# A change to a kernel

A Trainium2 kernel in raw Bass. Each change is traced through the code before it is run; then its result is given, and at the end why.

## The inputs

From the reference program:

~~~python
D_MODEL = 1024
BATCH = 1
SEQ = 512
DEPTH = 1
N_META = 16
CONV_WIDTH = 3
D_CONV = D_MODEL
CONV_GROUPS = 16
SB_HEAD_DIM = 64
SB_HEADS = 16
D_ATTN = SB_HEADS * SB_HEAD_DIM
N_BRANCH = 2
D_IN = 3 * D_CONV + 3 * D_ATTN + N_BRANCH * D_MODEL
D_FF = 2816
Q_BLOCK = 128
RMS_EPS = 1e-6
CHUNK = 64
SSM_WIDTH = 1024
SSM_GROUP = 16
SSM_GROUPS = SSM_WIDTH // SSM_GROUP
SSM_STATE = 64
DT_MIN = 1e-3
DT_MAX = 1e-1
MLA_HEADS = 16
QK_NOPE = 64
QK_ROPE = 32
V_HEAD = 64
Q_LORA = 256
KV_LORA = 256
MLA_WIDTH = MLA_HEADS * V_HEAD
ROPE_BASE = 10000.0
EPS = 1e-6
IN_SPLITS = (SSM_WIDTH, SSM_WIDTH, Q_LORA, KV_LORA, QK_ROPE, MLA_WIDTH, D_MODEL, D_MODEL)
IN_WIDTH = sum(IN_SPLITS)
_drawn_inputs = setup_inputs
def setup_inputs(seed=0):
    out = dict(first_inputs(seed))
    for name, value in second_inputs(seed + 1).items():
        if name != "x":
            out[name + "_2"] = value
    return out
def setup_inputs(seed=0):
    import zlib
    import numpy as np
    out = dict(_drawn_inputs(seed))
    spreads = {}
    factors = {'b_gate': 8.0,
     'b_ada_2': 6.686,
     'g_pre_2': 8.0,
     'ssm_log_dt_2': 34.12,
     'ssm_a_re_2': 64.0,
     'ssm_a_im_2': 24.296,
     'ssm_b_re_2': 36.664,
     'ssm_b_im_2': 37.4,
     'ssm_c_re_2': 35.4,
     'ssm_c_im_2': 37.784,
     'b_glu_2': 62.835,
     'g_q_norm_2': 8.0,
     'g_kv_norm_2': 8.0,
     'g_post_2': 50.31}
    for name, (base, spread) in spreads.items():
        noise = np.random.default_rng([zlib.crc32(name.encode()), seed]).standard_normal(out[name].shape)
        drawn = base * np.exp(spread * noise) if base else spread * noise
        out[name] = __import__('jax').numpy.asarray(drawn.astype(out[name].dtype))
    for name, factor in factors.items():
        out[name] = (out[name] * factor).astype(out[name].dtype)
    return out
~~~

## The kernel

This version passes the check below. Parts that the changes do not touch are left out, as marked.

~~~python
from contextlib import ExitStack
import concourse.bass as bass
from concourse import mybir
import numpy as np
F32 = mybir.dt.float32
F32R = mybir.dt.float32r
I32 = mybir.dt.int32
ALU = mybir.AluOpType
ACT = mybir.ActivationFunctionType
AX = mybir.AxisListType
P = 128
D = 1024
DT = D // P
META = 16
SEQ = 512
# ... lines 16 to 22 left out
FT = FF // P
# ... lines 24 to 59 left out
SCORE = 1440
# ... lines 61 to 67 left out
SUB = 8
NC = SEQ // SUB
PAIRS = GROUPS // 2
PT_ = PAIRS // DT
GT = GROUPS // DT
LATT = 256 // P
# ... lines 74 to 135 left out
def build(nc, weights, cond, params, tokens, bmat, cmat, positions, out):
    ctx = ExitStack()
    with ctx:
        def sem(name):
            return ctx.enter_context(nc.semaphore(name))
# ... lines 141 to 147 left out
        U = [40960 + UNIT * k for k in range(9)]
# ... lines 149 to 174 left out
        M1 = M0 + 4 * SCORE + 5120
        CT = sb("CT", [P, L1], M1)
        VT = sb("VT", [P, L1], M1 + 2112)
        CV = sb("CV", [P, L1], M1 + 4224)
        PP = sb("PP", [P, L1 + 2], M1 + 6336)
        RB = sb("RB", [P, 2, L1], M1 + 8480)
        SQ = sb("SQ", [P, 2, L1], M1 + 12704)
        KS = [KS0, sb("KS1", [P, KPAD], M1 + 12704, F32R)]
        M2 = M1 + 16928
        IDENT = sb("IDENT", [P, P], M2)
        ONES = sb("ONES", [P, P], M2 + 512)
        STAGE = sb("STAGE", [P, 2, P], M2 + 1024)
        NTRI = sb("NTRI", [P, P], M2 + 2048, F32R)
        NONE = sb("NONE", [P, P], M2 + 2560, F32R)
        CR = sb("CR", [P, 16], M2 + 3072)
        CHL = sb("CHL", [P, DT, 2], M2 + 3136, F32R)
        MST = sb("MST", [48, P], M2 + 1024)
        NP = params.shape[1]
        RSTD = sb("RSTD", [P, 8], M2 + 3200)
        PRM = sb("PRM", [P, NP], M2 + 3360)
        M3 = -(-(M2 + 3360 + NP * 4) // 32) * 32
        MB = sb("MB", [P, 24], M3)
        GG = sb("GG", [P, 16], M3 + 96)
        LATER = sb("LATER", [P, 432], M1 + 8480)
        GH = sb("GH", [P, 432], M1 + 8480 + 1728, F32R)
# ... lines 200 to 208 left out
        US = sb("US", [P, GROUPS, NC], V[2])
# ... lines 210 to 222 left out
        assert V[8] + 24576 + 4096 <= M2
        GST = sb("GST", [P, S2], M3 + 160)
        SA1 = sb("SA1", [P, L1], M1 + 4224)
# ... lines 226 to 231 left out
        def places(start, end):
            at = [start]
            def place(name, shape, dt=F32):
                size = 4 * int(np.prod(shape[1:]))
                t = sb(name, shape, at[0], dt)
                at[0] += -(-size // 32) * 32
                assert at[0] <= end, name
                return t
            return place, at
        place, at5 = places(V[5], V[6])
        UT = place("UT", [P, 2, SUB, NC])
# ... lines 243 to 248 left out
        assert tables_at + 4 * PAIRS * (4 * 8 + SUB + 1) == M1
        place, _ = places(tables_at, M1)
        WAR_ = place("WAR_", [P, PAIRS, 8])
        WAI = place("WAI", [P, PAIRS, 8])
        WBR = place("WBR", [P, PAIRS, 8])
        WBI = place("WBI", [P, PAIRS, 8])
        PWI = place("PWI", [P, PAIRS, SUB + 1])
        place, _ = places(M3 + 160 + 2048, 212800)
        PWR = place("PWR", [P, PAIRS, SUB + 1])
        MAG, COS, SIN, FR, FI = (place(f"PAR{i}", [P, PAIRS]) for i in range(5))
        place, _ = places(U[4], U[5])
        DTT, LRDT, THETA, TURNS, SINH, ABR, ABI, DEN, PT1, PT2, NUM = (place(f"SM{i}", [P, PAIRS]) for i in range(11))
        TS = place("TS", [P, 2, 4 * PAIRS])
        BM = place("BM", [P, 2, PAIRS, GP])
        C1 = place("C1", [P, PAIRS, GP])
        C2 = place("C2", [P, PAIRS, GP])
        BQ = [place(f"BQ{x}", [P, PAIRS, GP]) for x in range(2)]
        place, _ = places(U[5], U[3] + FT * SEQ * 4)
        RVR = place("RVR", [P, PAIRS, SUB])
        RVI = place("RVI", [P, PAIRS, SUB])
        BQR = [place(f"BQR{k}", [P, PT_, GP, SUB]) for k in range(2)]
        BQI = [place(f"BQI{k}", [P, PT_, GP, SUB]) for k in range(2)]
        BQ_ALIVE = (U[4] - U[3]) // (SEQ * 4)
        assert BQ_ALIVE == 8
        place, _ = places(M1 + 8480, M1 + 8480 + 4 * L1)
        TURN = [place(f"TURN{i}", [P, PAIRS]) for i in range(4)]
# ... lines 275 to 280 stand in the diff
        K1 = place("K1", [P, PT_, SUB + 1, GP])
        K2 = place("K2", [P, PT_, SUB + 1, GP])
        CQR = place("CQR", [P, PT_, SUB + 1, GP])
        CQI = place("CQI", [P, PT_, SUB + 1, GP])
        place, at6 = places(V[6], tables_at)
        BBR = place("BBR", [P, PAIRS, GP])
        BBI = place("BBI", [P, PAIRS, GP])
        YT = place("YT", [P, SUB, PT_, GP])
        DD = place("DD", [P, GROUPS, GP])
        CPR = [place(f"CPR{k}", [P, PT_, SUB + 1, GP]) for k in range(3)]
        CPI = [place(f"CPI{k}", [P, PT_, SUB + 1, GP]) for k in range(3)]
        GS = place("GS", [GP, GT * P])
# ... lines 293 to 300 stand in the diff
        V2 = place("V2", [P, PT_, NC])
        MT = place("MT", [P, PT_, NC])
        SR = [place(f"SR{k}", [P, PT_, NC + 1]) for k in range(2)]
        SI = [place(f"SI{k}", [P, PT_, NC + 1]) for k in range(2)]
        place, at8 = places(V[2], V[3])
        LQH = place("LQH", [P, LATT * S2], F32R)
        LQL = place("LQL", [P, LATT * S2], F32R)
        LKH = place("LKH", [P, LATT * S2], F32R)
        LKL = place("LKL", [P, LATT * S2], F32R)
        place, at9 = places(V[5], V[6])
        Q2H = [place(f"Q2H{x}", [P, S2], F32R) for x in range(2)]
        Q2L = [place(f"Q2L{x}", [P, S2], F32R) for x in range(2)]
        K2H = [place(f"K2H{x}", [P, S2], F32R) for x in range(2)]
        K2L = [place(f"K2L{x}", [P, S2], F32R) for x in range(2)]
        LATF = sb("LATF", [P, 2 * LATT * S2], V[6])
        place, at10 = places(V[8], M2)
        TAB = place("TAB", [P, S2])
        RO = place("RO", [P, S2])
        POSI = sb("POSI", [P, S2], V[8] + 2048, I32)
        PTH = place("PTH", [P, 4, S2], F32R)
        PTL = place("PTL", [P, 4, S2], F32R)
        V2H = place("V2H", [P, 4 * P], F32R)
        V2L = place("V2L", [P, 4 * P], F32R)
        PB = place("PB", [P, 2, S2])
        VZ = place("VZ", [P, S2])
        MX = place("MX", [P, 8])
        NM = place("NM", [P, 8])
        SU = place("SU", [P, 8])
        RC = place("RC", [P, 8])
        R2 = sb("R2", [P, S2], M2 + 1024)
        mod_dram = nc.dram_tensor("mod_dram", (2, 24 * P), F32).ap()
        u_dram = nc.dram_tensor("u_dram", (D, SUB, NC), F32).ap()
# ... lines 333 to 338 stand in the diff
        Z = nc.alloc_psum_tensor("Z", [P, 1536], F32)
        ZT = nc.alloc_psum_tensor("ZT", [P, 512], F32)
        PTB = [Z[:, 1024:1536], ZT[:]]
        YP = Z[:, 1024:1536]
        JV = [halves(j[:])[:, :, 0:HALF] for j in J]
        JK = [halves(j[:])[:, :, 0:HALFK] for j in J]
        ZC = Z[:, 1024:1032]
        def token_blocks(width):
            n = 4 if width <= SEQ else 6
            return n, width // n
        def spread_out(e, width):
            if width > SEQ:
                return halves(Z[:, 0:1024])[:, :, 0:width // 2]
            return Z[:, 512 * (e % 2):512 * (e % 2) + width]
        g_pre, g_mix, g_pref, g_ffn, b_gate, cw_mix, cw_ffn = (PARAM[k] for k in (
            "g_pre_mix", "g_post_mix", "g_pre_ffn", "g_post_ffn", "b_gate", "conv_w_mix", "conv_w_ffn"))
        (a_bada, a_gpre2, a_gpost2, a_glat, a_bglu, a_are, a_aim, a_ldt, a_d, a_inv, a_sgn) = (PARAM[k] for k in (
            "b_ada", "g_pre_2", "g_post_2", "g_lat", "b_glu", "a_re", "a_im", "log_dt", "ssm_d", "inv_freq", "sign"))
        in_landed = sem("in_landed")
        x_landed = sem("x_landed")
        h_landed = sem("h_landed")
        w_landed = [sem(f"w_landed{s}") for s in range(RAW)]
        w_hi = sem("w_hi")
        w_lo = sem("w_lo")
        job_done = sem("job_done")
# ... lines 364 to 369 left out
        sq_done = sem("sq_done")
# ... lines 371 to 373 left out
        r_spread = sem("r_spread")
        xf_ready = sem("xf_ready")
        xh_ready = sem("xh_ready")
        xl_ready = sem("xl_ready")
# ... lines 378 to 405 left out
        m_lo = sem("m_lo")
        u_copied = sem("u_copied")
        fconv_step = sem("fconv_step")
        gelu_done = sem("gelu_done")
        f_hi = sem("f_hi")
        f_lo = sem("f_lo")
        down_done = sem("down_done")
        stored = sem("stored")
        zeroed_pool = sem("zeroed_pool")
        res_saved = sem("res_saved")
        mat_landed = sem("mat_landed")
        mod_rows = sem("mod_rows")
        mod_turned = sem("mod_turned")
        mod_saved = sem("mod_saved")
        mod_landed = sem("mod_landed")
        setup = sem("setup")
        trig_in = sem("trig_in")
        trig_out = sem("trig_out")
        ut_copied = sem("ut_copied")
        u_stored = [sem(f"u_stored{k}") for k in range(2)]
        us_landed = [sem(f"us_landed{k}") for k in range(2)]
        pool_step = sem("pool_step")
        cm_landed = sem("cm_landed")
        nci_ready = sem("nci_ready")
        cq_ready = sem("cq_ready")
# ... lines 431 to 436 stand in the diff
        bp_landed = [sem(f"bp_landed{k}") for k in range(2)]
        dd_ready = sem("dd_ready")
        pow_ready = sem("pow_ready")
        bt_turned = sem("bt_turned")
        g_done = sem("g_done")
        tk_landed = sem("tk_landed")
        b_done = sem("b_done")
        s_ready = sem("s_ready")
        y_done = sem("y_done")
        tk_zeroed = sem("tk_zeroed")
        tables_ready = sem("tables_ready")
        ygelu = sem("ygelu")
        yt_turned = sem("yt_turned")
        y_half = sem("y_half")
        yg_ready = sem("yg_ready")
        pos_landed = sem("pos_landed")
        pattern = sem("pattern")
        up_done = sem("up_done")
        q_top = sem("q_top")
        rope_ready = sem("rope_ready")
        rope_hi = sem("rope_hi")
        q_ready = sem("q_ready")
        kr_ready = sem("kr_ready")
        k_hi = sem("k_hi")
        kr_hi = sem("kr_hi")
# ... lines 462 to 496 left out
        def _(sp):
# ... lines 498 to 520 left out
            def mix(m):
                for k, row in enumerate((2, 3, 6, 7, 4, 5, 8, 9)):
# ... lines 523 to 531 left out
                s = n % RAW
                sp.wait_ge(w_lo, val(n - RAW + 1))
                sp.dma_start(WR[:, s, :], weights[n]).then_inc(w_landed[s], 16)
            for m in range(DT):
                load_one(N_OUT + 2 + 2 * m)
                load_one(N_OUT + 3 + 2 * m)
                if m == 0:
                    sp.wait_ge(job_done, N_OUT)
                sp.dma_start(H[:, m * L1:(m + 1) * L1], x_view[:, m]).then_inc(h_landed, 16)
                if m == 0:
                    sp.dma_start(BM[:], bmat).then_inc(mat_landed, 16)
                if m == 5:
                    store_mod(2 * D, 4 * P, DT + 1)
            load_weights(N_UP + 2)
            store_mod(2 * D + 4 * P, 4 * P, DT + 2)
            stream(N_UP + 4, N_UP + 8)
            sp.wait_ge(mod_saved, 16 * (DT + 2))
            sp.dma_start(MST[:], mod_dram.rearrange("r (x p) -> (r x) p", p=P)).then_inc(mod_landed, 16)
            stream(N_UP + 8, N_U)
            for m in range(3):
                load_one(N_U + m)
            sp.wait_ge(h_ready, 2 * DT)
            sp.dma_start(res_dram, H[:].rearrange("p (m t) -> p m t", m=DT)[:, :, META:]).then_inc(res_saved, 16)
            def load_cp(m):
                for x, dst in enumerate((CPR[m % 3], CPI[m % 3])):
                    sp.dma_start(dst[:].rearrange("p a i q -> p (a i q)"), cp_dram[m, x]).then_inc(cp_landed[m % 3], 16)
# ... lines 558 to 563 stand in the diff
            def load_us(half):
                for k in range(2):
                    sp.wait_ge(u_stored[k], val(16 * (2 * half + 2)))
                g = slice(half * GROUPS // 2, (half + 1) * GROUPS // 2)
                src = u_dram.rearrange("(g p) j c -> (p j) g c", p=GP)
                sp.dma_start(US[:, g], src[:, g]).then_inc(us_landed[half], 16)
            for m in range(3, DT):
                load_one(N_U + m)
                if m >= 4:
                    store_u(m - 4)
                if m == 4:
                    sp.wait_ge(bb_stored, 32)
                    for x, dst in enumerate((BBR, BBI)):
                        sp.dma_start(dst[:].rearrange("p a q -> p (a q)"), bb_dram[x]).then_inc(bb_landed, 16)
                if m in (5, 6):
                    sp.wait_ge(bq_stored[0], 16 * DT)
                    sp.wait_ge(bq_stored[1], 16 * DT)
                    sp.wait_ge(cq_stored[0], 16 * DT)
                    sp.wait_ge(cq_stored[1], 16 * DT)
                    load_bp(m - 5)
# ... lines 584 to 589 stand in the diff
                load_one(N_SSM + k)
                if k == 0:
                    load_us(0)
                store_u(4 + k)
            def load_kernel(m):
                t = t_turned(m) + 1
                sp.wait_ge(read_out[slot(t)], nth(t) + 1)
                if positive(m - 1):
                    sp.wait_ge(y_done, val(m - 1))
                sp.wait_ge(tk_zeroed, m % 2 + 1)
                src = GS[:].rearrange("p (g n) -> p g n", g=GT)
                for j in range(SUB):
                    sp.dma_start(TK[m % 2][j::SUB, :, j * GP:], src[:, :, 0:P - j * GP]).then_inc(tk_landed, 16)
            load_kernel(0)
            load_us(1)
            for m in range(DT):
                if N_SSM + 4 + m < N_ATT:
                    load_one(N_SSM + 4 + m)
                if m + 2 < DT:
                    sp.wait_ge(bt_turned, m + 1)
                    load_bp(m + 2)
                if m >= 1 and m + 2 < DT:
                    sp.wait_ge(y_done, m)
# ... lines 613 to 618 stand in the diff
            def store_gate(m):
                m = as_lin(m)
                sp.wait_ge(raw_gate, val(2 * m + 1))
                sp.dma_start(gate_dram[cols(m, 1)].rearrange("a p n -> (a p) n"), GST[:]).then_inc(gate_stored, 16)
            def attend(m):
                load_row(N_ATT + 4 * m, ROW_ATT + 2 * m)
                load_row(N_ATT + 4 * m + 1, ROW_ATT + 2 * m + 1)
                if positive(m):
                    store_gate(m - 1)
                load_row(N_ATT + 4 * m + 2, ROW_MERGE + 4 * m)
                load_row(N_ATT + 4 * m + 3, ROW_MERGE + 4 * m + 1)
            repeat(sp, DT, 1, attend)
            def load_gate(m, x):
                sp.dma_start(GSB[x][:], gate_dram[cols(m, 1)].rearrange("a p n -> (a p) n"))\
                  .then_inc(gate_landed[x], 16)
            def glu(m):
                load_row(N_GLU + 2 * m, ROW_GLU + 2 * m)
                load_row(N_GLU + 2 * m + 1, ROW_GLU + 2 * m + 1)
            glu(0)
            store_gate(DT - 1)
            repeat(sp, DT - 1, 1, lambda i: glu(i + 1))
            sp.wait_ge(gate_stored, 16 * DT)
            sp.wait_ge(job_done, N_GLU)
            for x in range(2):
                load_gate(x, x)
# ... lines 644 to 662 left out
        def _(pe):
            def job(n, t, xh, xl, ready=None, before=0, start=0, half=HALF):
# ... lines 665 to 669 left out
                for k in range(8):
                    w = slice(k * P, (k + 1) * P)
                    if ready is not None:
                        pe.wait_ge(ready, before + k + 1)
                    for i, (ws, xs) in enumerate(((WH, xh), (WH, xl), (WL, xh))):
                        for h in range(2):
                            a = k * L1 + start + h * half
                            mm = pe.matmul(o[:, 512 * h:512 * h + half], ws[:, s, w], xs[:, a:a + half],
                                           start=(k == 0 and i == 0), stop=(k == 7 and i == 2))
                mm.then_inc(job_done, 1)
            def real(n, t):
# ... lines 681 to 683 left out
                for k in range(8):
                    w = slice(k * P, (k + 1) * P)
                    for i, (ws, xs) in enumerate(((WH, XH), (WH, XL), (WL, XH))):
                        mm = pe.matmul(J[t % 2][:, 0:SEQ], ws[:, n % SPLIT, w], xs[:, k * L1 + META:(k + 1) * L1],
                                       start=(k == 0 and i == 0), stop=(k == 7 and i == 2))
                mm.then_inc(job_done, 1)
            def ada(n, width, first, last, before):
# ... lines 691 to 697 left out
                for k in range(tiles):
                    for i, ws in enumerate((WH, WL)):
                        mm = pe.matmul(ZT[0:2, 0:width], CHL[:, k0 + k], ws[:, s, k * width:(k + 1) * width],
# ... lines 701 to 722 left out
            def spread(e, width):
# ... lines 724 to 726 left out
                for b in range(n):
                    if width > SEQ:
                        half, at = b // 3, b % 3 * w
                        dst, first = o[:, half, at:at + w], at == 0
                    else:
                        dst, first = o[:, b * w:(b + 1) * w], b == 0
                    mm = pe.matmul(dst, RSTD[0:w, b:b + 1].to_broadcast([w, P]), IDENT[0:w, 0:w],
                                   start=first, stop=True, skip_group_check=True)
                mm.then_inc(r_spread, 1)
# ... lines 736 to 739 left out
            def scores(h):
                h = as_lin(h)
                r = slice(64 * (h % 2), 64 * (h % 2) + 64)
# ... lines 743 to 777 left out
            def values(h, t):
# ... lines 779 to 786 left out
                for kt, a, b, c in parts:
                    half = a // HALF
                    at = 512 * half - HALF * half
                    for vs, ps in ((VH, AH), (VH, AL), (VL, AH)):
                        mm = pe.matmul(o[:, at + a:at + b], vs[:, kt * P:(kt + 1) * P], ps[:, c + a:c + b],
# ... lines 792 to 830 left out
            job(N_MIX, T_MIX + 1, XH, XL, xl_ready)
# ... lines 832 to 855 left out
            def up(i):
                first = i.reg is None and i.base == 0
                job(N_UP + 2 * i, T_UP + 2 * i, XH, XL, xl_ready if first else None, DT, start=LIVE, half=HALFK)
                real(N_UP + 2 * i + 1, T_UP + 2 * i + 1)
            repeat(pe, FT, 2, up)
            for m in range(DT):
                t = T_DOWN + m
                pe.wait_ge(read_out[slot(t)], nth(t))
                for k in range(FT):
                    b = FT * m + k
                    n, w = N_DOWN + b // 8, slice(b % 8 * P, (b % 8 + 1) * P)
# ... lines 867 to 870 left out
                    for i, (ws, xs) in enumerate(((WH, FH), (WH, FL), (WL, FH))):
                        mm = pe.matmul(J[t % 2][:, 0:SEQ], ws[:, n % SPLIT, w], xs[:, k * SEQ:(k + 1) * SEQ],
# ... lines 873 to 887 left out
            def job2(n, t, xh, xl, ready=None, before=0):
# ... lines 889 to 892 left out
                for k in range(8):
                    w = slice(k * P, (k + 1) * P)
                    if ready is not None:
                        pe.wait_ge(ready, before + k + 1)
                    for i, (ws, xs) in enumerate(((WH, xh), (WH, xl), (WL, xh))):
                        mm = pe.matmul(o[:, 0:S2], ws[:, s, w], xs[:, k * S2:(k + 1) * S2],
# ... lines 899 to 903 left out
            for m in range(DT - 1):
                job2(N_U + m, t_u(m), X2H, X2L, xl_ready if m == 0 else None, 2 * DT)
            def half_rows(x):
                return slice(64 * x, 64 * x + 64)
            def states_in(m):
# ... lines 909 to 911 left out
                for x, b in enumerate((BPR[m % 2], BPI[m % 2])):
# ... lines 913 to 921 left out
                for g in range(GT):
                    pr, r = g // 2, half_rows(g % 2)
                    for x, (bb, cp) in enumerate(((BBR, CPR[m % 3]), (BBI, CPI[m % 3]))):
# ... lines 925 to 933 left out
                for g in range(GT):
                    pr, r = g // 2, half_rows(g % 2)
                    for x in range(2):
                        at = 512 * (m % 2) + PT_ * NC * x + NC * pr
                        mm = pe.matmul(Z[r, at:at + NC], BT[:, x, P * pr + 64 * (g % 2):P * pr + 64 * (g % 2) + 64],
                                       US[:, GT * m + g], start=True, stop=True, skip_group_check=True)
                mm.then_inc(b_done, 1)
            def turn_y(m):
# ... lines 942 to 944 left out
                for i in range(SUB):
                    for x in range(2):
                        r = half_rows(x)
                        mm = pe.matmul(ZT[r, NC * i:NC * (i + 1)], YT[r, i].rearrange("p a q -> p (a q)"), IDENT[r, r],
# ... lines 949 to 952 left out
            for m in range(DT):
# ... lines 954 to 965 left out
                pe.wait_ge(s_ready, val(m + 1))
                for odd in range(2):
                    for x, (cp, st) in enumerate(((CPR[m % 3], SR[m % 2]), (CPI[m % 3], SI[m % 2]))):
                        for g in (odd, PT_ + 1 - odd, odd + 2, PT_ + 3 - odd):
                            pr, r, at = g // 2, half_rows(g % 2), P * (g % PT_)
                            mm = pe.matmul(YP[half_rows(g // PT_), at:at + P], st[r, pr, 0:NC],
# ... lines 972 to 988 left out
            pe.wait_ge(xl_ready, 3 * DT + LATT)
            def attend(m):
                n, t, h = N_ATT + 4 * m, T_ATT + 8 * m, 2 * m
                s = n % SPLIT
                def gate(j, first, last):
# ... lines 994 to 998 left out
                    for k in range(first, last):
                        w = slice(k * P, (k + 1) * P)
                        for i, (ws, xs) in enumerate(((WH, X2H), (WH, X2L), (WL, X2H))):
                            mm = pe.matmul(o, ws[:, (n + 2 + j) % SPLIT, w], xs[:, k * S2:(k + 1) * S2],
# ... lines 1003 to 1005 left out
                def up(j, turn, xh, xl):
                    pe.wait_ge(read_out[slot(turn)], nth(turn))
                    for k in range(LATT):
                        w = slice((LATT * j + k) * P, (LATT * j + k + 1) * P)
                        for i, (ws, xs) in enumerate(((WH, xh), (WH, xl), (WL, xh))):
                            mm = pe.matmul(J[turn % 2][:, 0:S2], ws[:, s, w], xs[:, k * S2:(k + 1) * S2],
# ... lines 1012 to 1017 left out
                if m.reg is None and m.base == 0:
                    pe.wait_ge(xl_ready, 3 * DT + 2 * LATT)
# ... lines 1020 to 1022 left out
                def score(u):
# ... lines 1024 to 1026 left out
                    for a, (qs, ks) in enumerate(((Q2H, K2H), (Q2H, K2L), (Q2L, K2H))):
# ... lines 1028 to 1038 left out
                def values2(x):
# ... lines 1040 to 1042 left out
                    for j in range(4):
                        for a, (vs, ps) in enumerate(((V2H, PTH), (V2H, PTL), (V2L, PTH))):
                            mm = pe.matmul(J[(t + 6 + x) % 2][:, P * j:S2], vs[:, P * j:P * (j + 1)],
                                           ps[:, j, P * j:], start=(j == 0 and a == 0), stop=(j == 3 and a == 2),
# ... lines 1047 to 1061 left out
                def z_m(first, last):
                    for k in range(first, last):
                        w = slice(k * P, (k + 1) * P)
                        for i, (ws, xs) in enumerate(((WH, X2H), (WH, X2L), (WL, X2H))):
                            mm = pe.matmul(J[(t + 5) % 2][:, 0:S2], ws[:, (n + 1) % SPLIT, w],
# ... lines 1067 to 1104 left out
        def _(act):
# ... lines 1106 to 1191 left out
            def head_out(h, m, t):
                h = as_lin(h)
                r = slice(64 * (h % 2), 64 * (h % 2) + 64)
# ... lines 1195 to 1240 left out
            def gates(m):
                n = N_GATE + 4 * m
                first = m.base == 0 and m.reg is None
                for j, g in enumerate((CT, CV)):
# ... lines 1245 to 1297 left out
                split_hi(n + 3)
                act.wait_ge(job_done, val(as_lin(n) + 1))
                if positive(3 * i):
                    act.wait_ge(fconv_step, val(3 * i))
                act.activation(halves(PP[:, 0:KEPT]), JK[as_lin(t) % 2], ACT.Copy).then_inc(read_out[t % 2], 1)
                split_hi(n + 4)
                act.wait_ge(fconv_step, val(3 * i + 3))
                if i.base or i.reg is not None:
                    act.wait_ge(read_out[slot(t - 1)], nth(t - 1) + 1)
                act.activation(VT[:, 0:SEQ], CV[:, 0:SEQ], ACT.Gelu_apprx_tanh).then_inc(gelu_done, 1)
                act.wait_ge(read_out[slot(t + 1)], nth(t + 1) + 1)
                act.activation(FH[:, cols(i * SEQ, SEQ)], CT[:, 0:SEQ], ACT.Copy).then_inc(f_hi, 1)
            repeat(act, BQ_ALIVE, 2, up)
            act.wait_ge(bq_ready, DT)
            for k in range(2):
                act.wait_ge(bq_stored[k], 16 * DT)
            act.wait_ge(bb_stored, 32)
            repeat(act, FT - BQ_ALIVE, 2, lambda i: up(i + BQ_ALIVE))
            n = N_DOWN + SPLIT - 1
            for m in range(DT):
                t = T_DOWN + m
                while n < down_slots_after(m):
                    split_hi(n)
                    n += 1
                if m % 4 == 3:
                    act.wait_ge(job_done, val(N_DOWN + FT * (m + 1) // 8))
# ... lines 1324 to 1329 stand in the diff
                q = as_lin(q)
                act.wait_ge(sq_summed, val(q - 1))
                return act.activation(SQ[:, q % 2, 0:S2], src, ACT.Square).then_inc(sq_done, 1)
            def result2(n, t):
                act.wait_ge(job_done, val(as_lin(n) + 1))
                return J[as_lin(t) % 2][:, 0:S2]
            for m in range(DT):
                act.wait_ge(h_ready, val(DT + m + 1))
                square2(Q_PRE2 + m, H[:, m * L1 + META:(m + 1) * L1])
            root(4, S2)
            for m in range(DT):
                act.wait_ge(xf_ready, val(2 * DT + m + 1))
                act.activation(X2H[:, m * S2:(m + 1) * S2], [CT, VT][m % 2][:, 0:S2], ACT.Identity,
                               bias=MB[:, m:m + 1]).then_inc(xh_ready, 1)
            def kernel_out(m):
                t = t_turned(m)
                act.wait_ge(bt_turned, val(m + 1))
                if positive(m):
                    act.wait_ge(b_done, val(m))
                act.activation(BT[:].rearrange("p x n -> p (x n)"), J[t % 2][:], ACT.Copy)\
                   .then_inc(read_out[t % 2], 1)
                act.wait_ge(g_done, val(m + 1))
                if positive(16 * SUB * m):
                    act.wait_ge(tk_landed, val(16 * SUB * m))
                act.activation(GS[:].rearrange("p (r x n) -> p x r n", x=2, n=P),
                               J[(t + 1) % 2][0:GP, :].rearrange("p (x r n) -> p x r n", x=2, n=P), ACT.Copy)\
# ... lines 1356 to 1394 left out
            for k in range(4):
# ... lines 1396 to 1405 left out
                dst = (LQH, LKH)[k // LATT]
                act.activation(dst[:, k % LATT * S2:(k % LATT + 1) * S2], [CT, VT][k % 2][:, 0:S2], ACT.Copy)\
# ... lines 1408 to 1472 left out
            for m in range(DT):
                s = slice(m * S2, (m + 1) * S2)
# ... lines 1475 to 1514 left out
        def _(dve):
            def split_lo(n):
# ... lines 1517 to 1520 left out
                dve.tensor_tensor(WL[:, n % SPLIT, :], WR[:, n % RAW, :], WH[:, n % SPLIT, :].bitcast(F32),
                                  ALU.subtract).then_inc(w_lo, 1)
            def low(dst, src, hi):
                return dve.tensor_tensor(dst, src, hi.bitcast(F32), ALU.subtract)
# ... lines 1525 to 1538 left out
            def rooted(e, width):
                dve.wait_ge(r_spread, val(e + 1))
# ... lines 1541 to 1543 left out
            def normed(src, g, e, r, count, start=0):
                def normed_lo(k):
                    s = slice(k * L1 + start, (k + 1) * L1)
                    dve.wait_ge(xh_ready, val(count * DT + k + 1))
                    low(XL[:, s], [CT, VT][k % 2][:, 0:L1 - start], XH[:, s]).then_inc(xl_ready, 1)
                for m in range(DT):
                    if m >= 2:
                        dve.wait_ge(xl_ready, val(count * DT + m - 1))
# ... lines 1552 to 1564 left out
            def q_lo(m, t):
                dve.wait_ge(qk_hi, val(2 * m + 1))
                for x in range(2):
                    r, other = slice(64 * x, 64 * x + 64), slice(64 - 64 * x, P - 64 * x)
                    ins = dve.scalar_tensor_tensor(out=halves(QS[x][other]), in0=JV[as_lin(t) % 2][r], scalar=0.125,
                                                   in1=halves(QS[x][r]).bitcast(F32), op0=ALU.mult, op1=ALU.subtract)
# ... lines 1571 to 1612 left out
            def head_out(h, m, t):
                h, t = as_lin(h), as_lin(t)
                r = slice(64 * (h % 2), 64 * (h % 2) + 64)
# ... lines 1616 to 1711 left out
            def link(ins):
                steps[0] += 1
                ins.then_inc(setup, 1)
                dve.wait_ge(setup, steps[0])
# ... lines 1716 to 1719 left out
            def cmul(o_r, o_i, a_r, a_i, b_r, b_i, t1, t2):
                mul(t1, a_r, b_r)
                mul(t2, a_i, b_i)
                add(o_r, t1, t2, ALU.subtract)
                mul(t1, a_r, b_i)
                mul(t2, a_i, b_r)
                add(o_i, t1, t2)
            def reduce_angle(x, n):
                link(dve.tensor_scalar(n, x, float(1 / (2 * np.pi)), MAGIC, ALU.mult, ALU.add))
                link(dve.tensor_scalar(n, n, MAGIC, None, ALU.subtract))
# ... lines 1730 to 1733 left out
            def parameters(part):
# ... lines 1735 to 1740 left out
                if part == 2:
# ... lines 1742 to 1750 left out
                    link(dve.tensor_scalar(NUM[:], ABR[:], 1.0, None, ALU.subtract))
                if part == 3:
# ... lines 1753 to 1758 left out
                    add(FI[:], PT1[:], PT2[:], ALU.subtract)
# ... lines 1760 to 1764 left out
                if part in (4, 5):
                    for k in ((1, 2), (4,))[part - 4]:
                        w = [P, PAIRS, k]
                        t1_, t2_ = (TS[:, x, 0:PAIRS * k].rearrange("p (a b) -> p a b", b=k) for x in range(2))
                        cmul(PWR[:, :, k + 1:2 * k + 1], PWI[:, :, k + 1:2 * k + 1],
                             PWR[:, :, k:k + 1].to_broadcast(w), PWI[:, :, k:k + 1].to_broadcast(w),
# ... lines 1771 to 1785 left out
            def add_normed(f, stride, g, r, count, start):
                for m in range(DT):
                    s = slice(m * L1 + start, (m + 1) * L1)
# ... lines 1789 to 1833 left out
            dve.wait_ge(mod_turned, 1)
            link(dve.tensor_tensor(MB[:], ZT[:, 0:24], PRM[:, a_bada:a_bada + 24], ALU.add))
            link(dve.tensor_tensor(MB[:], MB[:], ZT[:, 24:48], ALU.add))
            link(dve.scalar_tensor_tensor(out=GG[:, 0:8], in0=MB[:, 8:16], scalar=1.0, in1=PRM[:, a_gpre2:a_gpre2 + 8],
                                          op0=ALU.add, op1=ALU.mult))
            link(dve.tensor_tensor(GG[:, 8:16], MB[:, 16:24], PRM[:, a_gpost2:a_gpost2 + 8], ALU.mult))
            dve.wait_ge(h_ready, 2 * DT)
            r = root(4, Q_PRE2 + DT, HALFS)
            def low2(m):
                dve.wait_ge(xh_ready, val(2 * DT + m + 1))
                s = slice(m * S2, (m + 1) * S2)
                dve.scalar_tensor_tensor(out=X2L[:, s], in0=[CT, VT][m % 2][:, 0:S2], scalar=MB[:, m:m + 1],
                                         in1=X2H[:, s].bitcast(F32), op0=ALU.add, op1=ALU.subtract).then_inc(xl_ready, 1)
            for x in range(2):
                dve.wait_ge(cq_stored[x], 16 * DT)
            for m in range(DT):
                if m >= 2:
                    dve.wait_ge(xl_ready, val(2 * DT + m - 1))
                dve.scalar_tensor_tensor(out=[CT, VT][m % 2][:, 0:S2], in0=r, scalar=GG[:, m:m + 1],
                                         in1=H[:, m * L1 + META:(m + 1) * L1],
                                         op0=ALU.mult, op1=ALU.mult).then_inc(xf_ready, 1)
                if m:
                    low2(m - 1)
            low2(DT - 1)
            split_lo(N_U + 3)
# ... lines 1859 to 1871 stand in the diff
                mul(V1[:], br, wc)
                mul(V2[:], bi, ws)
                add(VR[:], V1[:], V2[:])
                mul(V1[:], bi, wc)
                mul(V2[:], br, ws)
                add(VI[:], V1[:], V2[:], ALU.subtract)
                flat = [x[:].rearrange("p a c -> p (a c)") for x in (MT, VR, VI, V1, V2)]
                link(dve.tensor_tensor_scan(flat[3], flat[0], flat[1], 0.0, ALU.mult, ALU.add))
                link(dve.tensor_tensor_scan(flat[4], flat[0], flat[2], 0.0, ALU.mult, ALU.add))
                if positive(m - 1):
                    dve.wait_ge(y_done, val(m - 1))
                mul(VR[:], V1[:], wc)
                mul(VI[:], V2[:], ws)
                add(SR[m % 2][:, :, 1:], VR[:], VI[:], ALU.subtract)
                mul(VR[:], V1[:], ws)
                mul(VI[:], V2[:], wc)
                dve.tensor_tensor(SI[m % 2][:, :, 1:], VR[:], VI[:], ALU.add).then_inc(s_ready, 1)
                dve.wait_ge(s_ready, m + 1)
            for m in range(DT):
                if m >= 2:
                    split_lo(N_U + 3 + m)
                dve.wait_ge(ut_copied, val(m + 1))
                dve.nop().then_inc(read_out[t_u(m) % 2], 1)
                if m == 1:
                    for k in range(2):
                        link(dve.memset(SR[k][:, :, 0:1], 0.0))
                        link(dve.memset(SI[k][:, :, 0:1], 0.0))
                    for x in range(2):
                        r, w = slice(64 * x, 64 * x + 64), [64, GROUPS, GP]
                        dve.tensor_tensor(DD[r], IDENT[r, 64 * x:64 * x + GP].unsqueeze(1).to_broadcast(w),
                                          PRM[r, a_d:a_d + GROUPS].unsqueeze(2).to_broadcast(w),
# ... lines 1903 to 1921 left out
            def low_lat(k):
                dve.wait_ge(xh_ready, val(3 * DT + k + 1))
                s = slice(k % LATT * S2, (k % LATT + 1) * S2)
                low((LQL, LKL)[k // LATT][:, s], [CT, VT][k % 2][:, 0:S2], (LQH, LKH)[k // LATT][:, s]).then_inc(xl_ready, 1)
            def latent(first, r):
                for k in range(first, first + LATT):
                    if k >= 2:
                        dve.wait_ge(xl_ready, val(3 * DT + k - 1))
# ... lines 1930 to 1953 left out
            def attend(m):
# ... lines 1955 to 1996 left out
                def gated(x):
                    r = slice(64 * x, 64 * x + 64)
# ... lines 1999 to 2023 left out
            for m in range(DT):
                s = slice(m * S2, (m + 1) * S2)
# ... lines 2026 to 2070 left out
            for m in range(DT):
                s = slice(m * S2, (m + 1) * S2)
# ... lines 2073 to 2076 left out
        def _(pool):
# ... lines 2078 to 2108 left out
            def link(ins):
                steps[0] += 1
                ins.then_inc(pool_step, 1)
                pool.wait_ge(pool_step, steps[0])
            def tt(o, x, y, op=ALU.mult):
                return pool.tensor_tensor(o, x, y, op)
            gather_squares(Q_MIX, SA1, KEPT)
            pool.wait_ge(pow_ready, 1)
            def turned(o_r, o_i, a_r, a_i, b_r, b_i, t1, t2):
                link(tt(t1, a_r, b_r))
                link(tt(t2, a_i, b_i))
                link(tt(o_r, t1, t2, ALU.subtract))
                link(tt(t1, a_r, b_i))
                link(tt(t2, a_i, b_r))
                link(tt(o_i, t1, t2, ALU.add))
            pool.wait_ge(mat_landed, 16)
            wide = [P, PAIRS, GP]
            turned(BQ[0][:], BQ[1][:], FR[:].unsqueeze(2).to_broadcast(wide), FI[:].unsqueeze(2).to_broadcast(wide),
# ... lines 2127 to 2132 left out
            def inputs(m):
                ps = slice(PT_ * m, PT_ * (m + 1))
                w = [P, PT_, GP, SUB]
                rr, ri = (x[:, ps].unsqueeze(2).to_broadcast(w) for x in (RVR, RVI))
                bbr, bbi = (x[:, ps].unsqueeze(3).to_broadcast(w) for x in BQ)
# ... lines 2138 to 2141 left out
                link(tt(k1, bbr, rr))
                link(tt(k2, bbi, ri))
                link(tt(BQR[m % 2][:], k1, k2, ALU.subtract))
                pool.dma_start(bp_dram[m, 0], BQR[m % 2][:].rearrange("p a q j -> p (a q j)")).then_inc(bq_stored[m % 2], 16)
                link(tt(k1, bbr, ri))
                link(tt(k2, bbi, rr))
                tt(BQI[m % 2][:], k1, k2, ALU.add).then_inc(bq_ready, 1)
                pool.wait_ge(bq_ready, m + 1)
                pool.dma_start(bp_dram[m, 1], BQI[m % 2][:].rearrange("p a q j -> p (a q j)")).then_inc(bq_stored[m % 2], 16)
            for m in range(DT):
                inputs(m)
            m8 = MAG[:]
            for _ in range(3):
                link(tt(m8, m8, m8))
            turns = [(COS[:], SIN[:]), (TURN[0][:], TURN[1][:]), (TURN[2][:], TURN[3][:])]
            def square_turn(k):
                turn, twice = (turns[0] if i == 0 else turns[1 + i % 2] for i in (k, k + 1))
                turned(*twice, *turn, *turn, TU1[:], TU2[:])
            for k in range(3):
                square_turn(k)
            for number, (wr, wi) in ((3, (WBR, WBI)), (6, (WAR_, WAI))):
                link(pool.memset(wr[:, :, 0:1], 1.0))
                link(pool.memset(wi[:, :, 0:1], 0.0))
                for k in (1, 2, 4):
                    w = [P, PAIRS, k]
                    t1_, t2_ = (TUW[:, x, 0:PAIRS * k].rearrange("p (a b) -> p a b", b=k) for x in range(2))
                    ur, ui = turns[1 + number % 2]
                    turned(wr[:, :, k:2 * k], wi[:, :, k:2 * k],
                           ur.unsqueeze(2).to_broadcast(w), ui.unsqueeze(2).to_broadcast(w),
                           wr[:, :, 0:k], wi[:, :, 0:k], t1_, t2_)
                    if number < 8:
# ... lines 2173 to 2178 stand in the diff
            pool.wait_ge(nci_ready, 1)
            def outputs(m):
                ps = slice(PT_ * m, PT_ * (m + 1))
                w = [P, PT_, SUB + 1, GP]
                pr, pi = (x[:, ps].unsqueeze(3).to_broadcast(w) for x in (PWR, PWI))
                cr, nci = CM[:, 0, ps].unsqueeze(2).to_broadcast(w), NCI[:, ps].unsqueeze(2).to_broadcast(w)
                link(tt(K1[:], cr, pr))
                link(tt(K2[:], nci, pi))
                if m:
                    pool.wait_ge(cq_stored[0], 16 * m)
                tt(CQR[:], K1[:], K2[:], ALU.add).then_inc(cq_ready, 1)
                pool.wait_ge(cq_ready, 2 * m + 1)
                pool.dma_start(cp_dram[m, 0], CQR[:].rearrange("p a i q -> p (a i q)")).then_inc(cq_stored[0], 16)
                link(tt(K1[:], nci, pr))
                link(tt(K2[:], cr, pi))
                if m:
                    pool.wait_ge(cq_stored[1], 16 * m)
                tt(CQI[:], K1[:], K2[:], ALU.subtract).then_inc(cq_ready, 1)
                pool.wait_ge(cq_ready, 2 * m + 2)
                pool.dma_start(cp_dram[m, 1], CQI[:].rearrange("p a i q -> p (a i q)")).then_inc(cq_stored[1], 16)
            outputs(0)
            for m in range(1, DT):
                outputs(m)
                if m < DT - 1:
                    gather_one(Q_FFN, m, SA1, SEQ)
# ... lines 2204 to 2231 left out
def interleave(*ws):
    return np.concatenate([w[:, None] for w in ws], axis=1)
INV_FREQ = np.tile(np.power(np.float32(10000.0), -np.arange(0, ROPE, 2, dtype=np.float32) / np.float32(ROPE)), 8)
SIGN = np.concatenate([np.full(64, 0.5), np.tile(np.repeat([-1.0, 1.0], 16), 2)]).astype(np.float32)
def kernel(**inputs):
# ... lines 2237 to 2301 left out
    aps = [nc.dram_tensor(n, x.shape, mybir.dt.from_np(x.dtype), kind="ExternalInput").ap()
           for n, x in arrays.items()]
    out = nc.dram_tensor("out", (D, SEQ), F32, kind="ExternalOutput").ap()
# ... lines 2305 to 2307 left out
~~~

## The check

Each version is built for the chip and then run in the instruction-level simulator with its race detector on. The run must end, and the outputs must be finite and agree with the reference within bounds. A version can fail by a data race, a semaphore race, a deadlock, NaN or inf, wrong values, a read of memory that it has not written, or a refusal by the build. The simulator fills memory that was never written with NaN and refuses most reads of bytes that still belong to an earlier tile.

## Change 1, to the kernel above

~~~diff
--- before.py
+++ after.py
@@ -275,6 +275,11 @@
         TU1 = place("TU1", [P, PAIRS])
         TU2 = place("TU2", [P, PAIRS])
         TUW = place("TUW", [P, 2, 4 * PAIRS])
+        place, _ = places(M1 + 12704, M2)
+        WQC = place("WQC", [P, PT_, 8, 8])
+        WQS = place("WQS", [P, PT_, 8, 8])
+        WK1 = place("WK1", [P, PT_, 8, 8])
+        WK2 = place("WK2", [P, PT_, 8, 8])
         place, _ = places(U[1], U[2])
         CM = place("CM", [P, 2, PAIRS, GP])
         NCI = place("NCI", [P, PAIRS, GP])
@@ -293,8 +298,8 @@
         BPR = [BPR, place("BPR1", [P, PT_, GP, SUB])]
         BPI = [BPI, place("BPI1", [P, PT_, GP, SUB])]
         place, at7 = places(M1, M2)
-        WC = place("WC", [P, PT_, 8, 8])
-        WS = place("WS", [P, PT_, 8, 8])
+        WC = [place(f"WC{k}", [P, PT_, 8, 8]) for k in range(2)]
+        WS = [place(f"WS{k}", [P, PT_, 8, 8]) for k in range(2)]
         VR = place("VR", [P, PT_, NC])
         VI = place("VI", [P, PT_, NC])
         V1 = place("V1", [P, PT_, NC])
@@ -333,6 +338,7 @@
         res_dram = nc.dram_tensor("res_dram", (P, DT, S2), F32).ap()
         cp_dram = nc.dram_tensor("cp_dram", (DT, 2, P, PT_ * (SUB + 1) * GP), F32).ap()
         bb_dram = nc.dram_tensor("bb_dram", (2, P, PAIRS * GP), F32).ap()
+        wt_dram = nc.dram_tensor("wt_dram", (DT, 2, P, PT_ * NC), F32).ap()
         bp_dram = nc.dram_tensor("bp_dram", (DT, 2, P, PT_ * SUB * GP), F32).ap()
         gate_dram = nc.dram_tensor("gate_dram", (DT, P, S2), F32).ap()
         J = [nc.alloc_psum_tensor(f"J{s}", [P, 1024], F32) for s in range(2)]
@@ -431,6 +437,9 @@
         cq_stored = [sem(f"cq_stored{x}") for x in range(2)]
         cp_landed = [sem(f"cp_landed{k}") for k in range(3)]
         bq_ready = sem("bq_ready")
+        wq_ready = sem("wq_ready")
+        wq_stored = [sem(f"wq_stored{x}") for x in range(2)]
+        wt_landed = [sem(f"wt_landed{k}") for k in range(2)]
         bb_stored = sem("bb_stored")
         bb_landed = sem("bb_landed")
         bq_stored = [sem(f"bq_stored{k}") for k in range(2)]
@@ -558,6 +567,9 @@
             def load_bp(m):
                 for x, dst in enumerate((BPR[m % 2], BPI[m % 2])):
                     sp.dma_start(dst[:].rearrange("p a q j -> p (a q j)"), bp_dram[m, x]).then_inc(bp_landed[m % 2], 16)
+            def load_turns(m):
+                for x, dst in enumerate((WC[m % 2], WS[m % 2])):
+                    sp.dma_start(dst[:].rearrange("p a b c -> p (a b c)"), wt_dram[m, x]).then_inc(wt_landed[m % 2], 16)
             def store_u(m):
                 sp.wait_ge(ut_copied, val(m + 1))
                 sp.dma_start(u_dram[m * P:(m + 1) * P], UT[:, m % 2]).then_inc(u_stored[m % 2], 16)
@@ -584,6 +596,11 @@
                     load_cp(m - 5)
                 if m == 7:
                     load_cp(2)
+                    sp.wait_ge(wq_stored[0], 16 * DT)
+                    sp.wait_ge(wq_stored[1], 16 * DT)
+                    sp.wait_ge(xl_ready, 3 * DT)
+                    load_turns(0)
+                    load_turns(1)
             sp.wait_ge(res_saved, 16)
             sp.wait_ge(xl_ready, 3 * DT)
             for k in range(4):
@@ -613,6 +630,9 @@
                     load_cp(m + 2)
                 if m + 1 < DT:
                     load_kernel(m + 1)
+                if m + 2 < DT:
+                    sp.wait_ge(s_ready, m + 1)
+                    load_turns(m + 2)
             for n in range(N_SSM + 4 + DT, N_ATT):
                 load_one(n)
             sp.dma_start(POSI[:], positions.partition_broadcast(P)).then_inc(pos_landed, 16)
@@ -1324,6 +1344,9 @@
                 else:
                     act.wait_ge(down_done, val(m + 1 - m // 4))
                 act.activation(F2[:, m * SEQ:(m + 1) * SEQ], J[t % 2][:, 0:SEQ], ACT.Copy)
+                if m == 0:
+                    for x in range(2):
+                        act.wait_ge(wq_stored[x], 16 * DT)
                 square(Q_FFN + m, halves(J[t % 2][:, 0:SEQ]), HALFS)
             root(3, SEQ)
             def square2(q, src):
@@ -1859,13 +1882,10 @@
             split_lo(N_U + 4)
             def states(m):
                 ps = slice(PT_ * m, PT_ * (m + 1))
-                w4 = [P, PT_, 8, 8]
-                cmul(WC[:], WS[:], WAR_[:, ps].unsqueeze(3).to_broadcast(w4), WAI[:, ps].unsqueeze(3).to_broadcast(w4),
-                     WBR[:, ps].unsqueeze(2).to_broadcast(w4), WBI[:, ps].unsqueeze(2).to_broadcast(w4),
-                     VR[:].rearrange("p a (b c) -> p a b c", b=8), VI[:].rearrange("p a (b c) -> p a b c", b=8))
                 link(dve.tensor_copy(MT[:], MAG[:, ps].unsqueeze(2).to_broadcast([P, PT_, NC])))
                 link(dve.memset(MT[:, :, 0:1], 0.0))
-                wc, ws = (x[:].rearrange("p a b c -> p a (b c)") for x in (WC, WS))
+                wc, ws = (x[m % 2][:].rearrange("p a b c -> p a (b c)") for x in (WC, WS))
+                dve.wait_ge(wt_landed[m % 2], 32 * (m // 2 + 1))
                 dve.wait_ge(b_done, val(m + 1))
                 br, bi = (Z[:, 512 * (m % 2) + PT_ * NC * x:512 * (m % 2) + PT_ * NC * (x + 1)]
                           .rearrange("p (a c) -> p a c", a=PT_) for x in range(2))
@@ -2173,6 +2193,28 @@
                         square_turn(number)
                     number += 1
             pool.nop().then_inc(tables_ready, 1)
+            def chunk_turns(m):
+                ps = slice(PT_ * m, PT_ * (m + 1))
+                w4 = [P, PT_, 8, 8]
+                ar, ai = (x[:, ps].unsqueeze(3).to_broadcast(w4) for x in (WAR_, WAI))
+                br, bi = (x[:, ps].unsqueeze(2).to_broadcast(w4) for x in (WBR, WBI))
+                link(tt(WK1[:], ar, br))
+                link(tt(WK2[:], ai, bi))
+                if m:
+                    pool.wait_ge(wq_stored[0], 16 * m)
+                tt(WQC[:], WK1[:], WK2[:], ALU.subtract).then_inc(wq_ready, 1)
+                pool.wait_ge(wq_ready, 2 * m + 1)
+                pool.dma_start(wt_dram[m, 0], WQC[:].rearrange("p a b c -> p (a b c)")).then_inc(wq_stored[0], 16)
+                link(tt(WK1[:], ar, bi))
+                link(tt(WK2[:], ai, br))
+                if m:
+                    pool.wait_ge(wq_stored[1], 16 * m)
+                tt(WQS[:], WK1[:], WK2[:], ALU.add).then_inc(wq_ready, 1)
+                pool.wait_ge(wq_ready, 2 * m + 2)
+                pool.dma_start(wt_dram[m, 1], WQS[:].rearrange("p a b c -> p (a b c)")).then_inc(wq_stored[1], 16)
+            pool.wait_ge(r_spread, 3)
+            for m in range(DT):
+                chunk_turns(m)
             pool.wait_ge(job_done, N_DOWN)
             pool.dma_start(CM[:], cmat).then_inc(cm_landed, 16)
             pool.wait_ge(cm_landed, 16)
~~~

### Trace

1. Hunks in order.
 - WQC, WQS, WK1, WK2 placed in M1+12704..M2.
 - WC and WS become pairs at M1, so VR onwards moves up.
 - `wt_dram` is added.
 - Semaphores added: wq_ready, wq_stored[2], wt_landed[2].
 - SP gains `load_turns`. It loads m=0,1 at m==7 of the U loop and m+2 in the kernel loop after s_ready.
 - ACT waits on wq_stored before the first Q_FFN square.
 - DVE `states` loses its cmul and waits on wt_landed.
 - Pool gains `chunk_turns`, after tables_ready and a wait on r_spread 3.

2. Space. GROUPS=64, PAIRS=32, PT_=4, NC=64, L1=528. Each [P,4,8,8] tile is 1024 bytes. The four WQ/WK tiles take 4096 of the 4224 bytes between M1+12704 and M2. The M1 set, as offsets from M1:
 - WC0, WC1, WS0, WS1: 0..4096.
 - VR 4096..5120, VI ..6144, V1 ..7168, V2 ..8192, MT ..9216.
 - SR0 9216..10272, SR1 ..11328, SI0 ..12384, SI1 ..13440 (1040 bytes padded to 1056).
 The end, 13440, is below 16928. It fits, but SI1 now covers 12704..13440, the start of SQ[0]. Before, it ended at 11392. Steps 5 and 6 take that up.

3. The Pool staging bytes alias SQ and KS1. Can Pool write them while a norm still reads SQ? `rooted` waits `r_spread, val(e + 1)`, `root(3, SEQ)` is the post-FFN norm and `root(4, S2)` the next, so r_spread 3 follows spread e=2, the pre-FFN norm. That spread reads RSTD, which derives from all the squares of that norm, so SQ has been consumed. KS1 belongs to the earlier attention, upstream of that norm. The printed up-phase code uses CT, VT, CV and PP, which end at M1+8456. GH ends at M1+11936 and RB at M1+12704. The next SQ writer is `square(Q_FFN + m)`, and ACT now waits wq_stored[0] and [1] at 128 before m=0. The last WQS DMA is issued after wq_ready 16, and the last WK1/WK2 reader is that same final add, so both full counts cover all four buffers.
 Can r_spread 3 depend on later Pool work? The earlier code stood at this point on `pool.wait_ge(job_done, N_DOWN)`, which needs the up jobs, and those need the pre-FFN norm's XL. Nothing after this point can therefore feed that norm. ACT's wait cannot cycle either: `chunk_turns` waits only on its own linked steps, wq_ready and its own DMAs, behind the wait on r_spread.

4. `chunk_turns` by hand.
 - m=0: WK1 and WK2 are linked, WQC raises wq_ready to 1, Pool waits 1 and issues the DMA. WK1 and WK2 are then overwritten, after their reader completed. WQS raises it to 2, Pool waits 2, DMA.
 - m=1: wq_stored[0] must be 16 before WQC is rewritten; then values 3 and 4.
 - m=7: waits at 112, values 15 and 16, ending at 128.
 Only one DMA per wq_stored semaphore is in flight, as the Trainium skill's DMA page asks with one semaphore per in-flight slot. Every Pool result is waited on before its reader, which meets the GPSIMD page's warning that consecutive Pool instructions are no barrier between cores. Operands are F32 in SBUF, legal for Pool.
 Values: ar·br−ai·bi and ar·bi+ai·br with the A tables broadcast over the last axis and the B tables over the middle one, exactly the removed cmul. `wt_dram[m, x]` is [P,256] and both sides flatten as (a b c). The WAR_/WBR tables were finished by linked Pool instructions.

5. First loads into WC/WS over CT and VT. SP waits wq_stored 128 twice and `xl_ready, 3 * DT`. The 24th increment is low2(7), after ACT's X2H reads (xh_ready) and all DVE writes of CT/VT. Both DRAM halves are complete. Could the xl_ready wait stall SP harmfully? The same wait stands directly after this loop, with nothing but res_saved between. It closes.
 The SI memsets at DVE's m==1 touch SI1 columns at 12384, 12644, 12904 and 13164, the last two inside SQ[0]. The Q_PRE2 squares were summed before `root(4, ...)` returned r to DVE, and the WQ DMAs finished before the Q_FFN squares, so these writes are ordered. MT, SR and SI0 fall on RB and the TURN scratch. DVE's r is a view of Z in PSUM, so its reads do not touch these bytes. Pool's TURN work precedes the cq stores, which DVE awaits through `dve.wait_ge(cq_stored[x], 16 * DT)`. That wait also orders DVE's remaining MAG read after m8, with the cmul gone.

6. Can a latent-norm square in SQ[0] land while PE still reads SI1 for y(7)? Those square lines, and the PE latent jobs, are left out. The printed order is suggestive: ACT's latent loop follows kernel_out, and LATF lies at V[6] over BBR, BBI, YT and part of DD. Writing LATF before `states_in(7)` has read BBR and BBI would destroy operands of the SSM loop whatever SI1's address, but that does not reach as far as y(7). No printed line shows a conflict; the ordering itself remains unseen.

7. Turn counts. Each `load_turns` gives 2×16=32.
 - m=0 waits 32 on [0], m=1 waits 32 on [1], m=2 waits 64 on [0], m=7 waits 128 on [1].
 - load_turns(2) goes out after s_ready 1, which follows DVE's wait for 32, so later increments cannot fill an earlier wait.
 - s_ready m+1 comes from the final SI add, and the readers of wc and ws (`mul(VI[:], V2[:], wc)` the last) precede linked steps. Overwriting WC[m%2] is safe.
 - At iteration 5 load_turns(7) is issued; iterations 6 and 7 issue none.

8. Does SP's new s_ready wait close a cycle? At iteration m, load_kernel(m+1) already waits for kernel_out(m+1)'s read_out, and kernel_out(m+1) waits `b_done, val(m + 1)`, which is the b_done that states(m) needs. load_kernel(m+1) also waits y_done m, more than the y_done m−1 that states(m) needs for SR/SI reuse. wt_landed for m was issued in the prologue or at iteration m−2. What follows the wait on SP, through iteration m+1, is load_turns(m+2), load_one(N_SSM+5+m), load_bp(m+3), load_cp(m+3), load_kernel(m+2) and load_turns(m+3), none a data input of states(m). Whether DVE runs a split_lo of such a later weight before states(m) is in the left-out lines 1903 to 1921; nothing printed places one there. The closing wait is the b_done already met.

9. Removed block. The cmul used VR and VI only as scratch, and both are written by add before use in the new code. V1 and V2 readers of the previous trip are linked. `link` counts are taken from steps[0], so they shift consistently. Five semaphores are added; the total cannot be formed from the printed lines.

10. Weighing. The riskiest new access is Pool's staging over SQ, closed by `pool.wait_ge(r_spread, 3)` in front and ACT's two waits for 16 * DT behind. SI1 over SQ and the SP s_ready wait have small unseen remainders. No fault follows from the printed lines, so the forecast is that the check passes.

Verdict before the run: it passes the check (chance of passing: 85 in 100).

### Result

The version passed the check. It also gave the right result on a Trainium2 chip.

## Why change 1 passed

A near version failed with a data race:

~~~text
RaceCondition: Single-core race (core 0)
WRITE(WK1_176) without proper synchronization with prior op READ(SQ_82) which is PE instruction #5611, but this WRITE is only synchronized with PE instructions through #5494.
Prior Instruction I-3438 :  PE Matmult wait:S[sq_done]>=24 out=[dt.float32@Z_set+1024:[[1536, 86], [1, 1]]] in=[dt.float32@ONES_85_set:[[128, 128], [1, 1]], dt.float32@SQ_82_set+528:[[1056, 128], [1, 86]]] start_tensor_calc=False stop_tensor_calc=True tile_size=(128, 128) tile_position=(0, 0) 
[cut]
~~~

From that version to this one:

~~~diff
--- before.py
+++ after.py
@@ -2213,4 +2213,5 @@
                 pool.wait_ge(wq_ready, 2 * m + 2)
                 pool.dma_start(wt_dram[m, 1], WQS[:].rearrange("p a b c -> p (a b c)")).then_inc(wq_stored[1], 16)
+            pool.wait_ge(r_spread, 3)
             for m in range(DT):
                 chunk_turns(m)
~~~

The easiest place to break is Pool's staging. WK1 spans M1+14752..15776, and the second half of SQ starts at M1+14816, so `link(tt(WK1[:], ar, br))`, the first write of `chunk_turns(0)`, can land on a square that PE has yet to read unless a wait holds it back.

The near version lacks only `pool.wait_ge(r_spread, 3)`. Its message names WRITE(WK1_176) against a PE matmul that waits `sq_done` >= 24 and reads SQ from element 528, which is byte M1+14816. Count 24 = 3*DT fits the third norm's squares. Pool was ordered with PE only through #5494, and the read is #5611.

With the wait, Pool starts after the third `mm.then_inc(r_spread, 1)`. That spread reads RSTD, which is formed from those squares, and the TensorE page of the Trainium skill says matmuls start and complete in program order, so the earlier PE reads of SQ are finished. The code and the message decide this; the page supports it.

On the far side, ACT's two waits for `16 * DT` on `wq_stored` precede the first Q_FFN square, so Pool's staging is finished with before SQ is reused. A version without those waits is not run.

The trace in hindsight. Step 3 decided it: it placed the staging over SQ and closed it with r_spread 3, which is the wait the near version lacks. Recounted: 4096 of 4224 bytes, SI1 ending at 13440, memset columns at 12384 to 13164, `wq_ready` 15 and 16, `wq_stored` 128, `wt_landed` 32 to 128, five semaphores. Step 5's list is incomplete: MT starts at 8192, so it also covers PP's tail up to 8456.

Step 6, on SI1 under a later latent square, and step 8, on DVE's order of `split_lo`, rested on left-out lines. The pass settles both for the simulator, and the correct chip result shows no hang there. Step 3's link from the squares to RSTD also crosses left-out lines; the message shows PE reading the squares against ONES, and the pass supports the rest.

To carry over. When precomputation moves to another engine and stages in reused bytes, find the last reader of the old contents on every engine and the first next writer, and check that a wait stands on each side of the staging.
